# A change to a kernel

A Trainium2 kernel in raw Bass for eight cores. Each change is traced through the code before it is run; then its result is given, and at the end why.

## The inputs

From the reference program:

~~~python
D_MODEL = 2048
BATCH = 4
SEQ = 2048
DEPTH = 1
DEC_BATCH = 128
DEC_SEQ = 1
RWKV_HEADS = 16
HEAD_SIZE = 64
RWKV_WIDTH = RWKV_HEADS * HEAD_SIZE
LORA_RANK = 64
LRU_WIDTH = 1024
LRU_BLOCKS = 16
LRU_BLOCK = LRU_WIDTH // LRU_BLOCKS
CONV_W = 4
LRU_C = 8.0
SHIFT_W = 3 * RWKV_WIDTH + 2 * LORA_RANK
IN_W = SHIFT_W + RWKV_WIDTH + 2 * LRU_WIDTH + 2 * D_MODEL
RMS_EPS = 1e-6
GN_EPS = 1e-5 * HEAD_SIZE
def setup_inputs(seed: int = 0) -> dict:
    key = jax.random.key(seed)
    ks = jax.random.split(key, 32)
    f32 = jnp.float32
    L = DEPTH
    def nrm(k, shape, scale):
        return jax.random.normal(k, shape, f32) * scale
    a_c = jax.random.uniform(ks[26], (L, LRU_WIDTH), f32, minval=0.9, maxval=0.999)
    a_base = a_c ** (1.0 / LRU_C)
    lru_lambda = jnp.log(a_base) - jnp.log1p(-a_base)
    return {
        "x_prompt": nrm(ks[0], (BATCH, SEQ, D_MODEL), 1.0),
        "x_sample": nrm(ks[1], (DEC_BATCH, DEC_SEQ, D_MODEL), 1.0),
        "state_shift": nrm(ks[2], (L, DEC_BATCH, SHIFT_W), 1.0),
        "state_wkv": nrm(ks[3], (L, DEC_BATCH, RWKV_HEADS, HEAD_SIZE, HEAD_SIZE), 0.3),
        "state_conv": nrm(ks[4], (L, DEC_BATCH, CONV_W - 1, LRU_WIDTH), 1.0),
        "state_lru": nrm(ks[5], (L, DEC_BATCH, LRU_WIDTH), 0.5),
        "norm_g": 1.0 + nrm(ks[6], (L, D_MODEL), 0.02),
        "w_in": nrm(ks[7], (L, D_MODEL, IN_W), D_MODEL ** -0.5),
        "rwkv_mu": jax.random.uniform(ks[8], (L, SHIFT_W), f32),
        "w_decay0": jax.random.uniform(ks[9], (L, RWKV_WIDTH), f32, minval=-5.0, maxval=-0.5),
        "w_decay_up": nrm(ks[10], (L, LORA_RANK, RWKV_WIDTH), 0.5 * LORA_RANK ** -0.5),
        "w_iclr0": nrm(ks[11], (L, RWKV_WIDTH), 0.3),
        "w_iclr_up": nrm(ks[12], (L, LORA_RANK, RWKV_WIDTH), LORA_RANK ** -0.5),
        "k_k": 0.85 + nrm(ks[13], (L, RWKV_WIDTH), 0.05),
        "k_a": 1.0 + nrm(ks[14], (L, RWKV_WIDTH), 0.05),
        "r_k": nrm(ks[15], (L, RWKV_HEADS, HEAD_SIZE), 0.1),
        "ln_x_g": 1.0 + nrm(ks[16], (L, RWKV_WIDTH), 0.02),
        "ln_x_b": nrm(ks[17], (L, RWKV_WIDTH), 0.02),
        "w_out_rwkv": nrm(ks[18], (L, RWKV_WIDTH, D_MODEL), RWKV_WIDTH ** -0.5),
        "conv_w": nrm(ks[19], (L, CONV_W, LRU_WIDTH), CONV_W ** -0.5),
        "conv_b": nrm(ks[20], (L, LRU_WIDTH), 0.02),
        "lru_gx_w": nrm(ks[21], (L, LRU_BLOCKS, LRU_BLOCK, LRU_BLOCK), LRU_BLOCK ** -0.5),
        "lru_gx_b": nrm(ks[22], (L, LRU_WIDTH), 0.02),
        "lru_ga_w": nrm(ks[23], (L, LRU_BLOCKS, LRU_BLOCK, LRU_BLOCK), LRU_BLOCK ** -0.5),
        "lru_ga_b": nrm(ks[24], (L, LRU_WIDTH), 0.02),
        "lru_lambda": lru_lambda,
        "w_out_lru": nrm(ks[25], (L, LRU_WIDTH, D_MODEL), LRU_WIDTH ** -0.5),
        "w_out": nrm(ks[27], (L, D_MODEL, D_MODEL), D_MODEL ** -0.5),
        "final_norm_g": 1.0 + nrm(ks[28], (D_MODEL,), 0.02),
    }
~~~

## The kernel

This version passes the check below. Parts that the changes do not touch are left out, as marked.

~~~python
import numpy as np
import concourse.bass as bass
import concourse.mybir as mybir
from concourse.bass_utils import run_bass_kernel_spmd
F32 = mybir.dt.float32
BF16 = mybir.dt.bfloat16
AF = mybir.ActivationFunctionType
ALU = mybir.AluOpType
AX = mybir.AxisListType
NCORES = 8
D = 2048
CW = 1024
INW = 10368
SHW = 3200
PT = 512
NS = 16
NCOL = PT + NS
NCH = 8
G0, MU0, WD0, WI0, KK0, KA0, RK0, LG0, LB0, CW0, CB0, GXB0, GAB0, LAM0, NPV = (
    0, 16, 41, 49, 57, 65, 73, 81, 89, 97, 129, 137, 145, 153, 161)
DSC = 0.6065306597126334
ROWS = [slice(0, 64), slice(64, 128)]
FULL = [False, False, True, True]
SAMP = [False, False, False, True]
RINGS = {"z": [0, 1], "m": [3, 4], "p": [2, 5, 6], "c": [7], "mz": [0, 1, 2], "my": [4, 5, 6], "ms": [3, 7]}
NW = 6
NWO = 11
TILES = [8, 0, 1, 2, 3, 4, 5, 6, 7]
def unit(n):
    return n // 16 * 2 + n % 2, n % 16 // 2
class Plan:
    def __init__(self):
        self.steps = []
        self.bank = {}
        self.fills = [0] * 8
        self.turn = dict.fromkeys(RINGS, 0)
        self.blocks = []
        self.block = {}
        self.last = []
        self.num = {}
        self.count = {}
        self.held = {}
    def fix(self, key, b):
        self.bank.setdefault(key, []).append((b, self.fills[b]))
        self.fills[b] += 1
    def take(self, key, name, n=1, until=None):
        for _ in range(n):
# ... lines 48 to 57 left out
            self.fix(key, b)
    def use(self, name, where, key):
        if name not in self.block:
            self.block[name] = len(self.blocks)
            self.blocks.append((name, where))
            self.last.append(key)
        self.last[self.block[name]] = key
# ... lines 65 to 83 left out
        elif k in ("xt", "xts", "st", "tk", "am", "y1", "lx", "ly", "wv", "ta", "pp", "rt", "y"):
# ... lines 85 to 87 left out
        elif k in ("kks", "bos", "pm", "pv"):
# ... lines 89 to 98 left out
        elif k in ("mz", "my"):
# ... lines 100 to 105 left out
        elif k == "fo":
            for cg in range(4):
                self.fix(st, self.num[st] % 2 * 4 + cg)
        self.steps.append(st)
WEIGHT = {"z": 2, "rg": 2, "lz": 2, "lg": 2, "h": 1.5, "g": 1.5, "y": 2, "kks": 2, "bos": 2, "pm": 3, "pv": 3, "lora": 1,
          "sb": 3}
LANES = {"z": (-2.0, -1.64), "e": (-1.55, -1.06), "t": (-1.03, -0.04), "h": (-0.2, 0.94), "p": (1.21, 1.88),
         "lz": (-0.23, 0.0), "lc": (0.34, 0.45), "le": (0.53, 0.64), "lg": (0.6, 0.87)}
def lane(steps, name, n):
    first, last = LANES[name]
    w = [0 if st[0] in ("sh", "rs", "lc", "lo") else WEIGHT.get(st[0], 1) for st in steps]
    out, done, mid = [], 0, first
    for st, v in zip(steps, w):
        mid = first + (last - first) * (done + v / 2) / max(sum(w), 1) if v else mid
        out.append((n + mid, st))
        done += v
    return out
def quarters(*key):
    return [key + (q,) for q in range(4)]
def unit_steps(n):
    p, hp = unit(n)
    full = FULL[p]
# ... lines 128 to 145 left out
        t += [("rt", p, hp)]
        h += [("y", p, hp), ("ye", p, hp)]
        if SAMP[p]:
            b += [("sb", p, hp, i) for i in range(5)] + [("sy", p, hp)]
        b += [("pm", p, hp)] + quarters("rg", p, hp)
        b += [("rs", p, hp), ("pv", p, hp), ("pn", p, hp), ("po", p, hp)]
    out = lane(z, "z", n) + lane(e, "e", n) + lane(t, "t", n) + lane(h, "h", n) + lane(b, "p", n)
    out += lane(quarters("lz", p, hp) + [("lc", p, hp)], "lz", n) + lane([("lgate", p, hp)], "lc", n)
    out += lane([("la", p, hp), ("lh", p, hp)], "le", n)
    return out + (lane(quarters("lg", p, hp) + [("lo", p, hp)], "lg", n) if full else [])
def xstage(p):
    return [("x", p, t) for t in range(4)] + [("xt", p, k) for k in range(16)]
def planned():
    plan = Plan()
    z0 = LANES["z"][0]
    rows = [(-9 + i / 32, st) for i, st in enumerate(xstage(0) + [("z24", 0)])]
    rows += [(z0 + i / 32, st) for i, st in enumerate(xstage(1) + [("z24", 1)] + [("st", i) for i in range(5)])]
    xs = xstage(2) + xstage(3) + [("x", 3, 4), ("xts", 3)]
    rows += [(1 + 12 * i / len(xs), st) for i, st in enumerate(xs)]
    rows += [(13.6, ("z24", 2)), (13.9, ("z24", 3))]
    for n in range(32):
        rows += unit_steps(n)
    out = [st for _, st in sorted(rows, key=lambda row: row[0])] + [("fence",)]
    for j in range(16):
        out += [("mz", j, 0), ("mz", j, 1), ("my", j, 0), ("my", j, 1)]
        if j:
            out.append(("ot", j - 1))
    out += [("fo", t) for t in TILES]
    for st in out:
        plan.add(*st)
    return plan
def build():
    nc = bass.Bass("TRN2", target_bir_lowering=False)
    plan = planned()
    pe, act, dve, pool, sp = nc.tensor, nc.scalar, nc.vector, nc.gpsimd, nc.sync
    def din(name, shape):
        return nc.dram_tensor(name, shape, F32, kind="ExternalInput").ap()
    def dout(name, shape):
        return nc.dram_tensor(name, shape, F32, kind="ExternalOutput").ap()
# ... lines 185 to 192 left out
    w_in = din("w_in", [INW // 128, 128, D])
    wdu_d = din("wdu", [64, CW])
    wiu_d = din("wiu", [64, CW])
    worw_d = din("worw", [16, 128, CW])
    wolru_d = din("wolru", [16, 128, CW])
    gxw_d = din("gxw", [16, 64, 64])
    gaw_d = din("gaw", [16, 64, 64])
    wout_d = din("wout", [16, 128, D])
# ... lines 201 to 212 left out
    def sb(name, shape, dt):
        return nc.sbuf_tensor("s_" + name, shape, dt).__enter__()
    pb = [nc.psum_tensor("pb%d" % i, [128, 512], F32).__enter__() for i in range(8)]
# ... lines 216 to 219 left out
    I2 = sb("I2", [128, 64], BF16)
# ... lines 221 to 223 left out
    one = sb("one", [128, 1], F32)
    mask2 = sb("mask2", [128, 2, 64], BF16)
    maskY = sb("maskY", [128, 64], BF16)
# ... lines 227 to 232 left out
    lora_w = sb("lora_w", [128, CW], BF16)
    GXW = sb("GXW", [128, 8, 64], BF16)
    GAW = sb("GAW", [128, 8, 64], BF16)
# ... lines 236 to 248 left out
    SMP2 = sb("SMP", [128, 3, 6, NS], F32)
# ... lines 250 to 252 left out
    SA = sb("SA", [128, NS], F32)
    hlast = sb("hlast", [128, 16, 1], BF16)
    LW = sb("LW", [128, 2 * PT + NS], BF16)
    hTB = sb("hTB", [128, 16, 2 * PT + NS], BF16)
    HA = sb("HA", [128, 16, 2 * PT + NS], BF16)
    hTA = HA
    ORT, OGT = HA[:, 0:8, :], HA[:, 8:16, :]
    HT = [hTA, hTB]
    WB = [sb("WB%d" % i, [128, 16, 128], BF16) for i in range(NW)]
    AN = 25344
    ARENA = sb("ARENA", [128, AN], F32)
    at = [0]
    def carve(nbytes, dt=F32):
        o = at[0]
        at[0] += nbytes // 4
        assert at[0] <= AN, at[0]
        x = ARENA[:, o:o + nbytes // 4]
        return x if dt == F32 else x.bitcast(BF16)
    def blocks(nbytes, *shape):
        x = carve(nbytes, BF16)
        if len(shape) == 2:
            return x.rearrange("p (c l) -> p c l", l=shape[1])
        return x.rearrange("p (w c l) -> p w c l", c=shape[1], l=shape[2])
# ... lines 276 to 279 left out
    YT, SQ, SILp = [carve(NCOL * 4) for _ in range(3)]
    T3 = carve(NS * 64 * 4).rearrange("p (s k) -> p s k", k=64)
    SWt = carve(NS * 64 * 4).rearrange("p (s k) -> p s k", k=64)
    DG = carve(NS * 64 * 2, BF16)
    BONb = [carve(NCOL * 2, BF16) for _ in range(4)]
    RTP = [blocks(1024, NCH, 64) for _ in range(2)]
# ... lines 286 to 288 left out
    RKV = [Rt, Kt, Vt]
    EPt = carve(NCH * 65 * 4).rearrange("p (c l) -> p c l", l=65)
    lru0 = at[0]
    XP, XC, GX, GA, E2t, SG = [carve(NCOL * 4) for _ in range(6)]
    XT1 = ARENA[:, lru0:lru0 + D]
    XS = carve(NS * 4)
    XCB = carve(NCOL * 2, BF16)
    ARP = [blocks(2048, NCH, 128) for _ in range(2)]
    KTP, BTP, VBP = [[blocks(1024, NCH, 64) for _ in range(2)] for _ in range(3)]
    states = at[0]
    TOKP = [blocks(3072, 3, NCH, 64) for _ in range(2)]
    AW = blocks(2048, 2, NCH, 64)
    MSKP = [blocks(2048, 2, NCH, 64) for _ in range(2)]
    MSBP = [blocks(2048, 2, NCH, 64) for _ in range(2)]
    XQ = [blocks(2048, 2, NCH, 64) for _ in range(2)]
    YL = [blocks(1024, NCH, 64) for _ in range(2)]
    TAUP = [blocks(2048, 2, NCH, 64) for _ in range(2)]
    PTP = [blocks(1024, NCH, 64) for _ in range(2)]
    HBP = [blocks((NCH + 1) * 128, NCH + 1, 64) for _ in range(2)]
    HD = [carve(64 * 4) for _ in range(2)]
    STIN = [ARENA[0:NS, states + o:states + o + w] for o, w in ((0, SHW), (SHW, 3072), (SHW + 3072, 1024))]
    at[0] = 0
    MT = carve(16 * (2 * PT + NS) * 2, BF16).rearrange("p (j c) -> p j c", j=16)
    WOB = [[blocks(2048, 8, 128) for _ in range(2)] for _ in range(2)]
    GT = [[carve(PT * 4) for _ in range(2)] + [carve(NS * 4)] for _ in range(2)]
    STG = [carve(PT * 4) for _ in range(2)]
    JUNK = [WOB[q // 2][q % 2].rearrange("p a b -> p (a b)").bitcast(F32) for q in range(4)]
    WOUT = [carve(D * 2, BF16) for _ in range(NWO)]
    hflat = hTB[:].rearrange("p a b -> p (a b)").bitcast(F32)
    OUTB = [hflat[:, i * D:(i + 1) * D] for i in range(3)]
    FG = hflat[:, 3 * D:4 * D]
    def pv(off, i):
        return pvec[:, off + i:off + i + 1]
    def c3(t):
        return t[:, 0:PT].rearrange("p (c l) -> p c l", l=64)
    sems = {}
    def s(name):
        if name not in sems:
            sems[name] = nc.alloc_semaphore(name=name)
        return sems[name]
    def room(key, i=0):
        b, u = plan.bank[key][i]
        return s("done%d" % b), u
    def fill(key, i=0):
        return s("full%d" % plan.bank[key][i][0])
    def filled(key, i=0):
        b, u = plan.bank[key][i]
        return s("full%d" % b), u + 1
    def empty(key, i=0):
        return s("done%d" % plan.bank[key][i][0])
    def emptied(key, i=0):
        b, u = plan.bank[key][i]
        return s("done%d" % b), u + 1
    def num(*st):
        return plan.num[st]
    def ps(key, i=0):
        return pb[plan.bank[key][i][0]]
    def nu(p, hp):
        return p // 2 * 16 + hp * 2 + p % 2
    def fu(p, hp):
        return nu(p, hp) - 16
    def before(p, hp, k):
        return unit(nu(p, hp) - k)
    def ocols(p):
        return slice(p % 2 * PT, p % 2 * PT + width(p))
    def parts(p):
        return [slice(0, PT), slice(PT, NCOL)] if SAMP[p] else [slice(0, PT)]
    def width(p):
        return NCOL if SAMP[p] else PT
    def plan_am(p, hp, x):
        return [("am", p, hp, x, g) for g in (range(2) if FULL[p] else range(1))]
    def wslot(k):
        return WB[k % NW]
    def cols(p):
        return slice(p % 2 * PT, p % 2 * PT + PT)
    def program_pool():
        pool.memset(ident_f[:], 0.0).then_inc(s("pset"), 1)
        pool.wait_ge(s("pset"), 1)
        pool.affine_select(out=ident_f[:], in_=ident_f[:], pattern=[[-1, 128]], compare_op=ALU.not_equal, fill=1.0,
                           base=0, channel_multiplier=1).then_inc(s("ident"), 1)
        for k, (name, where) in enumerate(plan.blocks):
            if k == 4:
                pool.dma_start(out=lora_w[0:64, :], in_=wdu_d[:, :]).then_inc(s("ld_lw"), 16)
                pool.dma_start(out=lora_w[64:128, :], in_=wiu_d[:, :]).then_inc(s("ld_lw2"), 16)
                for h2 in range(2):
                    o = slice(h2 * 64, (h2 + 1) * 64)
                    pool.dma_start(out=GXW[o, :, :], in_=gxw_d.rearrange("(hb h2) i j -> h2 i hb j", h2=2)[h2]).then_inc(s("ld_gx%d" % h2), 16)
                    pool.dma_start(out=GAW[o, :, :], in_=gaw_d.rearrange("(hb h2) i j -> h2 i hb j", h2=2)[h2]).then_inc(s("ld_ga%d" % h2), 16)
                pool.memset(mask2[:], 1.0).then_inc(s("pset"), 1)
                pool.memset(maskY[:], 1.0).then_inc(s("pset"), 1)
                pool.wait_ge(s("pset"), 3)
                pool.affine_select(out=mask2[0:64, 0, :], in_=mask2[0:64, 0, :], pattern=[[1, 64]], compare_op=ALU.is_gt, fill=0.0,
                                   base=0, channel_multiplier=-1)
                pool.affine_select(out=mask2[0:64, 1, :], in_=mask2[0:64, 1, :], pattern=[[1, 64]], compare_op=ALU.is_ge, fill=0.0,
                                   base=0, channel_multiplier=-1)
                pool.affine_select(out=maskY[0:64, :], in_=maskY[0:64, :], pattern=[[-1, 64]], compare_op=ALU.is_gt, fill=0.0,
                                   base=0, channel_multiplier=1).then_inc(s("pset"), 1)
                pool.wait_ge(s("pset"), 4)
                pool.dma_start(out=mask2[64:128, :, :], in_=mask2[0:64, :, :]).then_inc(s("masks"), 16)
                pool.dma_start(out=maskY[64:128, :], in_=maskY[0:64, :]).then_inc(s("masksY"), 16)
            if k >= NW:
                pool.wait_ge(*filled(plan.last[k - NW], -1))
            pool.dma_start(out=wslot(k)[:].rearrange("p a b -> p (a b)"), in_=w_in[where]).then_inc(s("wb%d" % (k % NW)), 16)
            if name[0] == "mz":
                j, i = name[1:]
                if j < 2:
                    pool.wait_ge(s("fence"), 3)
                else:
                    pool.wait_ge(*filled(("my", j - 2, i), -1))
                pool.dma_start(out=WOB[j % 2][i].rearrange("p a b -> p (a b)"), in_=(worw_d, wolru_d)[i][j]).then_inc(
                    s("ab%d%d" % (j % 2, i)), 16)
                if i and 2 <= j < 2 + NWO:
                    pool.dma_start(out=WOUT[j - 2], in_=wout_d[j - 2]).then_inc(s("ld_wo"), 16)
        for j in range(NWO, 16):
            k = len(plan.blocks) + j - NWO
            pool.wait_ge(*filled(plan.last[k - NW], -1))
            pool.dma_start(out=wslot(k)[:].rearrange("p a b -> p (a b)"), in_=wout_d[j]).then_inc(s("wb%d" % (k % NW)), 16)
    xload, used = {}, [0, 0]
    for st in plan.steps:
        if st[0] == "x":
            b = st[2] % 2 if st[1] < 2 else 0
            xload[st] = (b, used[b])
            used[b] += 1
    STP = [(0, 0, 16), (0, 16, 9), (1, 0, 16), (1, 16, 8), (2, 0, 8)]
    OT = [[(shcP[0][:], 25), (hcar[:], 8)], [(convc[:, q, :], 8) for q in range(3)]]
# ... lines 414 to 416 left out
    def ot_dst(i):
        if i < 11:
            g = (i - 4) * 512
            return o_shs[:, g:min(g + 512, SHW)]
        g = (i - 11) % 2 * 512
        return o_lrus[:, g:g + 512] if i < 13 else o_convs[:, 2, g:g + 512]
# ... lines 423 to 426 left out
    def out_load(i):
        t = TILES[i]
        if t < 8:
            sp.dma_start(out=OUTB[i % 3], in_=xrows[2 + t // 4][t % 4 * 128:(t % 4 + 1) * 128, :]).then_inc(
                s("ld_ob%d" % (i % 3)), 16)
        else:
            sp.dma_start(out=OUTB[i % 3][0:NS, :], in_=xs_d[:, :]).then_inc(s("ld_ob%d" % (i % 3)), 16)
    def program_sp():
        sp.dma_start(out=pvec[:], in_=pvec_d[:, :]).then_inc(s("ld_pvec"), 16)
        sp.dma_start(out=flag[:], in_=flag_d[:, :]).then_inc(s("ld_flag"), 16)
        for st in plan.steps:
# ... lines 438 to 457 left out
            elif k == "sb" and st[3] == 0:
                hp = st[2]
                if hp:
                    sp.wait_ge(s("o_wkvs"), 16 * hp)
                    sp.wait_ge(s("sy"), hp)
                else:
                    sp.wait_ge(*emptied(("xts", 3)))
                sp.dma_start(out=SWt, in_=swkv_d.rearrange("s (hp h2) v k -> hp (h2 v) s k", h2=2)[hp]).then_inc(
                    s("ld_swt"), 16)
            elif k == "sy":
                hp = st[2]
                sp.wait_ge(s("sw2"), hp + 1)
                sp.dma_start(out=o_wkvs.rearrange("s (hp h2) v k -> hp (h2 v) s k", h2=2)[hp], in_=SWt).then_inc(
                    s("o_wkvs"), 16)
            elif k == "ot":
# ... lines 473 to 490 left out
            elif k == "fo":
                i, t = num(*st), st[1]
                if i == 0:
                    sp.wait_ge(*filled(("mz", 15, 1), -1))
                    sp.dma_start(out=FG, in_=fng_d.partition_broadcast(128)).then_inc(s("ld_fg"), 16)
                    for ii in range(3):
# ... lines 497 to 515 left out
    def program_pe():
        def ready(name):
            kb = plan.block[name]
            pe.wait_ge(s("wb%d" % (kb % NW)), 16 * (kb // NW + 1))
            return wslot(kb)
        def samples(key, i, wt, rhs, kcs=16):
            pe.wait_ge(*room(key, i))
            for kc in range(kcs):
                x = pe.matmul(ps(key, i)[:, 0:NS], lhsT=wt[:, kc, :], rhs=rhs[:, kc, 2 * PT:2 * PT + NS], start=(kc == 0),
                              stop=(kc == kcs - 1))
            x.then_inc(fill(key, i), 1)
        def head_sums(key, p, src, mat):
            for i, c in enumerate(parts(p)):
                pe.wait_ge(*room(key, i))
                pe.matmul(ps(key, i)[:, 0:c.stop - c.start], lhsT=mat[:], rhs=src[:, c], start=True,
                          stop=True).then_inc(fill(key, i), 1)
        def both(n=NCH, first=0):
            return [(ch, ROWS[h2]) for ch in range(first, first + n) for h2 in range(2)]
        pe.wait_ge(s("setup"), 1)
        for st in plan.steps:
# ... lines 536 to 540 left out
            AR, KT, BT, VB, TOK, MSK, MSB, TAU, PT_, RT, HB = [x[u] for x in (
# ... lines 542 to 828 left out
    def program_act():
# ... lines 830 to 834 left out
        for st in plan.steps:
# ... lines 836 to 886 left out
            elif k == "lora":
                hp = st[2]
                i = 0
                for dst, off in ((CL, WD0), (AI, WI0)):
                    for c in parts(p):
# ... lines 892 to 896 left out
                        act.activation(out=dst[:, c], in_=ps(st, i)[:, 0:c.stop - c.start], func=AF.Sigmoid,
                                       bias=pv(off, hp)).then_inc(empty(st, i), 1)
                        i += 1
            elif k == "kk":
                hp = st[2]
                act.wait_ge(s("shd"), num("sh", p, hp, 1) + 1)
                act.activation(out=T2[:, 0:ncol], in_=Kt[:, 0:ncol], func=AF.Square, scale=pv(KK0, hp)).then_inc(
                    s("sq"), 1)
            elif k == "kkr":
                act.wait_ge(*emptied(("kks", p, st[2]), -1))
                act.wait_ge(*emptied(("kks", p, st[2])))
                act.activation(out=T2[:, 0:ncol], in_=T2[:, 0:ncol], func=AF.Ln).then_inc(s("rs1"), 1)
                act.wait_ge(s("rs1"), n + 1)
                act.activation(out=T2[:, 0:ncol], in_=T2[:, 0:ncol], func=AF.Exp, scale=-0.5).then_inc(s("rs"), 1)
            elif k == "av":
                hp = st[2]
                for i in range(len(plan.bank[("lora", p, hp)])):
                    act.wait_ge(*emptied(("lora", p, hp), i))
                act.activation(out=KM[:, 0:ncol], in_=AI[:, 0:ncol], func=AF.Identity, scale=pv(KA0, hp),
                               bias=omka[:, hp:hp + 1]).then_inc(s("t1"), 1)
            elif k == "ex":
                act.wait_ge(s("scan"), n + 1)
                act.activation(out=EPt[:, :, 1:65], in_=c3(CL), func=AF.Exp, scale=-DSC).then_inc(s("ep"), 1)
                act.wait_ge(s("ep"), n + 1)
                act.activation(out=CL[:, 0:PT], in_=CL[:, 0:PT], func=AF.Exp, scale=DSC).then_inc(s("ex"), 1)
            elif k == "b2":
                hp = st[2]
# ... lines 924 to 927 left out
                if samp:
                    SMP = SMP2[:, hp % 3]
                    if hp >= 3:
                        act.wait_ge(s("sy"), hp - 2)
                    act.wait_ge(s("km"), n + 1)
                    act.wait_ge(s("bv"), n + 1)
                    act.wait_ge(s("shd"), num("sh", p, hp, 2) + 1)
                    for i, t_ in enumerate((T2, AI, KM, Rt, Vt)):
                        act.copy(out=SMP[:, i, :], in_=t_[:, PT:NCOL])
                    act.activation(out=SMP[:, 5, :], in_=CL[:, PT:NCOL], func=AF.Exp, scale=-DSC).then_inc(s("smp"), 1)
            elif k == "tk" and st[3] == 0:
                act.wait_ge(*filled(st))
# ... lines 940 to 961 left out
            elif k == "h0":
# ... lines 963 to 973 left out
                act.wait_ge(s("dl"), n + 1)
                act.activation(out=HD[0][:], in_=Hf[:, hp, :], func=AF.Identity, scale=DLtP[n % 3][:, 0:1]).then_inc(
                    s("hd"), 1)
            elif k == "h" and st[3] < 7:
                hp, ch = st[2:]
                act.wait_ge(s("hf"), 7 * n + ch + 1)
                act.activation(out=HD[(ch + 1) % 2][:], in_=Hf[:, hp, :], func=AF.Identity,
                               scale=DLtP[n % 3][:, ch + 1:ch + 2]).then_inc(s("hd"), 1)
            elif k == "ye":
                f = fu(p, st[2])
# ... lines 984 to 986 left out
            elif k == "pm":
                f = fu(p, st[2])
                act.wait_ge(s("ort"), f)
                for i in range(len(parts(p))):
                    act.wait_ge(*emptied(st, i))
                act.activation(out=SQ[:, 0:ncol], in_=YT[:, 0:ncol], func=AF.Square).then_inc(s("p1"), 1)
            elif k == "pv":
                f = fu(p, st[2])
                for i, c in enumerate(parts(p)):
                    act.wait_ge(*filled(st, i))
                    act.activation(out=SQ[:, c], in_=ps(st, i)[:, 0:c.stop - c.start], func=AF.Ln, scale=1.0 / 64,
                                   bias=geps[:, 0:1]).then_inc(empty(st, i), 1)
                for i in range(len(parts(p))):
                    act.wait_ge(*emptied(st, i))
                act.activation(out=SQ[:, 0:ncol], in_=SQ[:, 0:ncol], func=AF.Exp, scale=-0.5).then_inc(s("px"), 1)
            elif k == "rs":
                key = ("rg",) + st[1:]
                act.wait_ge(s("ort"), fu(p, st[2]))
                for i, c in enumerate(parts(p)):
                    act.wait_ge(*filled(key, i))
                    act.activation(out=SILp[:, c], in_=ps(key, i)[:, 0:c.stop - c.start], func=AF.Silu).then_inc(
                        empty(key, i), 1)
            elif k == "lc":
                lb = st[2]
                if n == 0:
                    act.wait_ge(s("xn"), 8)
                else:
                    act.wait_ge(s("conv"), n)
# ... lines 1015 to 1023 left out
                if samp:
                    act.copy(out=convT[:, lb, 0, :], in_=XS[:, 0:NS])
                act.copy(out=XCB[:, 0:ncol], in_=XC[:, 0:ncol]).then_inc(s("xcb"), 1)
            elif k == "lgate":
                lb = st[2]
# ... lines 1029 to 1031 left out
                for dst, off in ((GX, GXB0), (GA, GAB0)):
                    for c in parts(p):
                        act.wait_ge(*filled(st, i))
                        act.activation(out=dst[:, c], in_=ps(st, i)[:, 0:c.stop - c.start], func=AF.Sigmoid,
                                       bias=pv(off, lb)).then_inc(empty(st, i), 1)
                        i += 1
            elif k == "la":
# ... lines 1039 to 1042 left out
                    act.wait_ge(s("hc"), n)
                if n > 16:
                    act.wait_ge(s("og"), n - 16)
                act.activation(out=E2t[:, 0:ncol], in_=GA[:, 0:ncol], func=AF.Exp, scale=nsp2[:, lb:lb + 1]).then_inc(
                    s("e2"), 1)
                act.wait_ge(s("e2"), n + 1)
                act.activation(out=GA[:, 0:ncol], in_=GA[:, 0:ncol], func=AF.Exp, scale=nsp[:, lb:lb + 1])
                act.activation(out=E2t[:, 0:ncol], in_=E2t[:, 0:ncol], func=AF.Sqrt, scale=-1.0,
                               bias=one[:, 0:1]).then_inc(s("mu"), 1)
            elif k == "lh" and samp:
                lb = st[2]
                act.wait_ge(s("hs"), n + 1)
                act.copy(out=hlruT[:, lb, :], in_=E2t[:, PT:NCOL])
            elif k == "lo":
                if n > 16:
                    act.wait_ge(s("og"), n - 16)
                key = ("lg",) + st[1:]
                for i, c in enumerate(parts(p)):
                    act.wait_ge(*filled(key, i))
                    act.activation(out=SG[:, c], in_=ps(key, i)[:, 0:c.stop - c.start], func=AF.Silu).then_inc(
                        empty(key, i), 1)
            elif k == "mz":
                j, i2 = st[1:]
                for h in range(3):
                    w = PT if h < 2 else NS
                    act.wait_ge(*filled(st, h))
                    if j:
                        act.wait_ge(s("mt"), 3 * (j - 1) + h + 1)
                    act.activation(out=GT[i2][h], in_=ps(st, h)[:, 0:w], func=AF.Sigmoid).then_inc(empty(st, h), 1)
            elif k == "fo":
                i = num(*st)
# ... lines 1074 to 1080 left out
                act.activation(out=tq2[0:m, i % 2:i % 2 + 1], in_=tq1[0:m, i % 2:i % 2 + 1], func=AF.Ln, scale=1.0 / D,
                               bias=xeps[0:m, 0:1]).then_inc(s("fl"), 1)
                act.wait_ge(s("fl"), i + 1)
                act.activation(out=rstd[0:m, i % 2:i % 2 + 1], in_=tq2[0:m, i % 2:i % 2 + 1], func=AF.Exp,
                               scale=-0.5).then_inc(s("fr"), 1)
    def program_dve():
        dve.wait_ge(s("ident"), 1)
# ... lines 1088 to 1122 left out
        for st in plan.steps:
# ... lines 1124 to 1128 left out
            AR, MSK, MSB, HB = ARP[u], MSKP[u], MSBP[u], HBP[u]
            if k == "fence":
                dve.wait_ge(s("o_wkvs"), 16 * 8)
                dve.drain().then_inc(s("fence"), 1)
                dve.wait_ge(s("fence"), 3)
            elif k == "st":
                which, g0, m = STP[st[1]]
# ... lines 1136 to 1151 left out
            elif k == "xts":
                dve.wait_ge(*filled(st))
                dve.tensor_tensor(out=hTB[:, :, 2 * PT:2 * PT + NS],
                                  in0=ps(st)[:].bitcast(BF16)[:, 0:16 * NS].rearrange("p (k s) -> p k s", s=NS),
                                  in1=pvec[:, G0:G0 + 16].unsqueeze(2).broadcast_to([128, 16, NS]), op=ALU.mult).then_inc(
                                      empty(st), 1)
            elif k == "h0" and p == 2:
# ... lines 1159 to 1162 left out
            elif k in ("z24", "sh"):
# ... lines 1164 to 1171 left out
                if k == "sh" and st[3] == 2:
                    VB = VBP[u].rearrange("p c l -> p (c l)")
# ... lines 1174 to 1203 left out
            elif k == "av":
                hp = st[2]
                dve.wait_ge(s("rs"), n + 1)
                dve.scalar_tensor_tensor(out=T2[:, 0:ncol], in0=Kt[:, 0:ncol], scalar=nkk[:, hp:hp + 1],
                                         in1=T2[:, 0:ncol], op0=ALU.mult, op1=ALU.mult).then_inc(s("av"), 1)
                dve.wait_ge(s("t1"), n + 1)
                dve.wait_ge(s("av"), n + 1)
                dve.scalar_tensor_tensor(out=AI[:, 0:ncol], in0=T2[:, 0:ncol], scalar=-1.0, in1=AI[:, 0:ncol],
                                         op0=ALU.mult, op1=ALU.mult).then_inc(s("bv"), 1)
            elif k == "km":
                dve.tensor_tensor(out=KM[:, 0:ncol], in0=Kt[:, 0:ncol], in1=KM[:, 0:ncol], op=ALU.mult).then_inc(
                    s("km"), 1)
            elif k == "bo":
# ... lines 1217 to 1243 left out
            elif k == "am":
# ... lines 1245 to 1247 left out
                if n == 0:
                    dve.wait_ge(s("masks"), 16)
                    dve.wait_ge(s("masksY"), 16)
                if n >= 2 and g == 0:
                    q, h = before(p, st[2], 2)
                    if FULL[q]:
                        dve.wait_ge(*filled(("y", q, h)))
                if full:
                    dve.tensor_tensor(out=dst[:, :, g * 4:(g + 1) * 4, :],
                                      in0=ps(st)[:].rearrange("p (w a m) -> p w a m", w=2, m=64),
                                      in1=mask2[:].unsqueeze(2).broadcast_to([128, 2, 4, 64]), op=ALU.mult).then_inc(empty(st), 1)
                else:
                    dve.tensor_tensor(out=dst[:, 0, :, :], in0=ps(st)[:].rearrange("p (a m) -> p a m", m=64),
                                      in1=mask2[:, 0, :].unsqueeze(1).broadcast_to([128, NCH, 64]), op=ALU.mult).then_inc(empty(st), 1)
            elif k == "y1":
                dve.wait_ge(*filled(st))
                dve.tensor_tensor(out=YL[0], in0=ps(st)[:].rearrange("p (a m) -> p a m", m=64),
                                  in1=maskY[:].unsqueeze(1).broadcast_to([128, NCH, 64]), op=ALU.mult).then_inc(empty(st), 1)
            elif k == "qa":
                for x in plan_am(p, st[2], 1):
                    dve.wait_ge(*emptied(x))
                dve.tensor_tensor(out=XQ[1][:, 1, :, :], in0=MSB[:, 0, :, :],
                                  in1=I2[:].unsqueeze(1).broadcast_to([128, NCH, 64]), op=ALU.add).then_inc(s("qa"), 1)
            elif k == "tk" and st[3] == 1:
                dve.wait_ge(*filled(st))
# ... lines 1273 to 1293 left out
            elif k == "h":
# ... lines 1295 to 1306 left out
                if ch < 7:
                    dve.wait_ge(s("hf"), 7 * n + ch + 1)
                    dve.tensor_copy(out=HB[:, ch + 1, :], in_=Hf[:, hp, :]).then_inc(s("hb"), 1)
            elif k == "sb":
                hp, i5 = st[2:]
                SMP = SMP2[:, hp % 3]
                which = (0, 5, 1, 2, 3)[i5]
                if i5 == 0:
                    dve.wait_ge(s("smp"), hp + 1)
                dve.tensor_tensor(out=DG.rearrange("p (s k) -> p s k", k=64),
                                  in0=I2[:].unsqueeze(1).broadcast_to([128, NS, 64]),
                                  in1=SMP[:, which, :].unsqueeze(2).broadcast_to([128, NS, 64]),
                                  op=ALU.mult).then_inc(s("dg"), 1)
                if i5 == 0:
                    dve.wait_ge(s("ld_swt"), 16 * (hp + 1))
                if i5 == 2:
                    dve.wait_ge(s("sa"), hp + 1)
                if i5 == 4:
                    dve.wait_ge(s("sw2"), hp + 1)
                for hf in range(2):
                    ss = slice(hf * 8, (hf + 1) * 8)
                    x = ps(st, hf)[:, 0:512].rearrange("p (s k) -> p s k", k=64)
                    dve.wait_ge(*filled(st, hf))
                    if i5 in (0, 4):
# ... lines 1331 to 1336 left out
                                          op=ALU.mult).then_inc(empty(st, hf), 1)
                dve.wait_ge(*emptied(st, 1))
                dve.wait_ge(*emptied(st, 0))
                if i5 == 0:
                    dve.tensor_reduce(out=SA[:], in_=T3, axis=AX.X, op=ALU.add).then_inc(s("sa"), 1)
                elif i5 in (2, 3):
                    if i5 == 3:
                        dve.wait_ge(s("sw1"), hp + 1)
                    dve.tensor_tensor(out=SWt, in0=SWt, in1=T3, op=ALU.add).then_inc(s("sw%d" % (i5 - 1)), 1)
                elif i5 == 4:
                    dve.tensor_reduce(out=YT[:, PT:NCOL], in_=T3, axis=AX.X, op=ALU.add).then_inc(s("sy"), 1)
            elif k == "pm":
                for i, c in enumerate(parts(p)):
                    dve.wait_ge(*filled(st, i))
                    dve.tensor_copy(out=YT[:, c], in_=ps(st, i)[:, 0:c.stop - c.start]).then_inc(empty(st, i), 1)
            elif k == "pn":
                hp = st[2]
                f = fu(p, hp)
                dve.wait_ge(s("px"), f + 1)
                dve.scalar_tensor_tensor(out=YT[:, 0:ncol], in0=YT[:, 0:ncol], scalar=pv(LG0, hp), in1=SQ[:, 0:ncol],
                                         op0=ALU.mult, op1=ALU.mult).then_inc(s("yn"), 1)
            elif k == "po":
                hp = st[2]
                f = fu(p, hp)
                dve.wait_ge(s("yn"), f + 1)
                dve.tensor_tensor(out=YT[:, 0:ncol], in0=YT[:, 0:ncol], in1=BONb[n % 4][:, 0:ncol], op=ALU.add).then_inc(
                    s("yb"), 1)
                for i in range(len(parts(p))):
                    dve.wait_ge(*emptied(("rg",) + st[1:], i))
                dve.wait_ge(s("yb"), f + 1)
                dve.scalar_tensor_tensor(out=ORT[:, hp, ocols(p)], in0=YT[:, 0:ncol], scalar=pv(LB0, hp),
                                         in1=SILp[:, 0:ncol], op0=ALU.add, op1=ALU.mult).then_inc(s("ort"), 1)
            elif k == "lc":
                lb = st[2]
# ... lines 1371 to 1407 left out
            elif k == "lh":
                lb = st[2]
                dve.wait_ge(s("mu"), n + 1)
                dve.wait_ge(s("conv"), n + 1)
                dve.tensor_tensor(out=E2t[:, 0:ncol], in0=E2t[:, 0:ncol], in1=GX[:, 0:ncol], op=ALU.mult).then_inc(
                    s("mgx"), 1)
                dve.wait_ge(s("mgx"), n + 1)
                dve.tensor_tensor(out=E2t[:, 0:ncol], in0=E2t[:, 0:ncol], in1=XC[:, 0:ncol], op=ALU.mult).then_inc(
                    s("mxc"), 1)
                dve.wait_ge(s("mxc"), n + 1)
# ... lines 1418 to 1423 left out
                    i = dve.tensor_tensor(out=E2t[:, PT:NCOL], in0=GA[:, PT:NCOL], in1=E2t[:, PT:NCOL], op=ALU.add)
                i.then_inc(s("hs"), 1)
                dve.wait_ge(s("hs"), n + 1)
                dve.tensor_copy(out=hcar[:, lb:lb + 1], in_=E2t[:, PT - 1:PT]).then_inc(s("hc"), 1)
            elif k == "lo":
                lb = st[2]
                for i in range(len(parts(p))):
                    dve.wait_ge(*emptied(("lg",) + st[1:], i))
                dve.wait_ge(s("hs"), n + 1)
                dve.tensor_tensor(out=OGT[:, lb, ocols(p)], in0=E2t[:, 0:ncol], in1=SG[:, 0:ncol], op=ALU.mult).then_inc(
                    s("og"), 1)
            elif k == "my":
                j, i2 = st[1:]
                for h in range(3):
                    w, c = (PT, cols(h)) if h < 2 else (NS, slice(2 * PT, 2 * PT + NS))
                    dve.wait_ge(*filled(st, h))
                    dve.wait_ge(*emptied(("mz", j, i2), h))
                    dve.tensor_tensor(out=GT[i2][h], in0=ps(st, h)[:, 0:w], in1=GT[i2][h], op=ALU.mult).then_inc(
                        empty(st, h), 1)
                    if i2:
                        dve.wait_ge(*emptied(("my", j, 0), h))
                        dve.wait_ge(*emptied(st, h))
                        dve.tensor_tensor(out=MT[:, j, c], in0=GT[0][h], in1=GT[1][h], op=ALU.add).then_inc(s("mt"), 1)
# ... lines 1447 to 1484 left out
_CACHE = {}
def _pvec(inp):
    def colz(v):
        v = np.asarray(v, np.float32).reshape(-1)
        return v.reshape(-1, 128).T
    parts = [colz(inp["norm_g"][0]), colz(inp["rwkv_mu"][0]), colz(inp["w_decay0"][0]), colz(inp["w_iclr0"][0]),
             colz(inp["k_k"][0]), colz(inp["k_a"][0]), colz(inp["r_k"][0]), colz(inp["ln_x_g"][0]),
             colz(inp["ln_x_b"][0]), colz(inp["conv_w"][0]), colz(inp["conv_b"][0]), colz(inp["lru_gx_b"][0]),
             colz(inp["lru_ga_b"][0]), colz(inp["lru_lambda"][0])]
    pv = np.ascontiguousarray(np.concatenate(parts, axis=1), dtype=np.float32)
    assert pv.shape == (128, NPV), pv.shape
    return pv
def _blocks(w, rows, cols):
    w = np.asarray(w, np.float32)
    a, b = w.shape[0] // (rows * 128), w.shape[1] // cols
    w = w.reshape(a, rows, 128, b, cols).transpose(0, 3, 2, 1, 4)
    return np.ascontiguousarray(w.reshape(a, b, 128, rows * cols))
def kernel(**inp):
# ... lines 1503 to 1529 left out
    R = res.results
# ... lines 1531 to 1544 left out
~~~

## The check

Each version is built for the chip and then run in the instruction-level simulator with its race detector on. The run must end, and the outputs must be finite and agree with the reference within bounds. A version can fail by a data race, a semaphore race, a deadlock, NaN or inf, wrong values, a read of memory that it has not written, or a refusal by the build. The simulator fills memory that was never written with NaN and refuses most reads of bytes that still belong to an earlier tile. The race detector takes semaphore waits and drains, with what follows from them, as order. Queue order serves between TensorE's matmuls and transposes, except in the row-tile case below; on another engine it does not order a compute instruction's write after an earlier compute instruction's read, whatever the distance. It also counts as data races, when nothing orders them, two engines on one PSUM bank and 32-partition quadrant, reads included; two matmuls from different row tiles of one tiling mode into one bank and quadrant; and two Pool instructions in which different Q7 cores both read or both write the same 16 partitions, the cores being counted from each operand's start partition. A wait on an engine's compute instruction covers its earlier compute instructions. Most reads of SBUF or PSUM bytes last written under another tensor's name are refused, padding included.

## Change 1, to the kernel above

~~~diff
--- before.py
+++ after.py
@@ -366,43 +366,72 @@
         pool.wait_ge(s("pset"), 1)
         pool.affine_select(out=ident_f[:], in_=ident_f[:], pattern=[[-1, 128]], compare_op=ALU.not_equal, fill=1.0,
                            base=0, channel_multiplier=1).then_inc(s("ident"), 1)
-        for k, (name, where) in enumerate(plan.blocks):
-            if k == 4:
-                pool.dma_start(out=lora_w[0:64, :], in_=wdu_d[:, :]).then_inc(s("ld_lw"), 16)
-                pool.dma_start(out=lora_w[64:128, :], in_=wiu_d[:, :]).then_inc(s("ld_lw2"), 16)
-                for h2 in range(2):
-                    o = slice(h2 * 64, (h2 + 1) * 64)
-                    pool.dma_start(out=GXW[o, :, :], in_=gxw_d.rearrange("(hb h2) i j -> h2 i hb j", h2=2)[h2]).then_inc(s("ld_gx%d" % h2), 16)
-                    pool.dma_start(out=GAW[o, :, :], in_=gaw_d.rearrange("(hb h2) i j -> h2 i hb j", h2=2)[h2]).then_inc(s("ld_ga%d" % h2), 16)
-                pool.memset(mask2[:], 1.0).then_inc(s("pset"), 1)
-                pool.memset(maskY[:], 1.0).then_inc(s("pset"), 1)
-                pool.wait_ge(s("pset"), 3)
-                pool.affine_select(out=mask2[0:64, 0, :], in_=mask2[0:64, 0, :], pattern=[[1, 64]], compare_op=ALU.is_gt, fill=0.0,
-                                   base=0, channel_multiplier=-1)
-                pool.affine_select(out=mask2[0:64, 1, :], in_=mask2[0:64, 1, :], pattern=[[1, 64]], compare_op=ALU.is_ge, fill=0.0,
-                                   base=0, channel_multiplier=-1)
-                pool.affine_select(out=maskY[0:64, :], in_=maskY[0:64, :], pattern=[[-1, 64]], compare_op=ALU.is_gt, fill=0.0,
-                                   base=0, channel_multiplier=1).then_inc(s("pset"), 1)
-                pool.wait_ge(s("pset"), 4)
-                pool.dma_start(out=mask2[64:128, :, :], in_=mask2[0:64, :, :]).then_inc(s("masks"), 16)
-                pool.dma_start(out=maskY[64:128, :], in_=maskY[0:64, :]).then_inc(s("masksY"), 16)
+        def load(k):
             if k >= NW:
                 pool.wait_ge(*filled(plan.last[k - NW], -1))
-            pool.dma_start(out=wslot(k)[:].rearrange("p a b -> p (a b)"), in_=w_in[where]).then_inc(s("wb%d" % (k % NW)), 16)
-            if name[0] == "mz":
-                j, i = name[1:]
-                if j < 2:
-                    pool.wait_ge(s("fence"), 3)
-                else:
+            if k < len(plan.blocks):
+                where = w_in[plan.blocks[k][1]]
+            else:
+                where = wout_d[NWO + k - len(plan.blocks)]
+            pool.dma_start(out=wslot(k)[:].rearrange("p a b -> p (a b)"), in_=where).then_inc(s("wb%d" % (k % NW)), 16)
+        def load_branches(j):
+            for i in range(2):
+                if j >= 2:
                     pool.wait_ge(*filled(("my", j - 2, i), -1))
                 pool.dma_start(out=WOB[j % 2][i].rearrange("p a b -> p (a b)"), in_=(worw_d, wolru_d)[i][j]).then_inc(
                     s("ab%d%d" % (j % 2, i)), 16)
-                if i and 2 <= j < 2 + NWO:
-                    pool.dma_start(out=WOUT[j - 2], in_=wout_d[j - 2]).then_inc(s("ld_wo"), 16)
-        for j in range(NWO, 16):
-            k = len(plan.blocks) + j - NWO
-            pool.wait_ge(*filled(plan.last[k - NW], -1))
-            pool.dma_start(out=wslot(k)[:].rearrange("p a b -> p (a b)"), in_=wout_d[j]).then_inc(s("wb%d" % (k % NW)), 16)
+            if 2 <= j < 2 + NWO:
+                pool.dma_start(out=WOUT[j - 2], in_=wout_d[j - 2]).then_inc(s("ld_wo"), 16)
+        for k in range(4):
+            load(k)
+            pool.dma_start(out=lora_w[0:64, :], in_=wdu_d[:, :]).then_inc(s("ld_lw"), 16)
+            pool.dma_start(out=lora_w[64:128, :], in_=wiu_d[:, :]).then_inc(s("ld_lw2"), 16)
+            for h2 in range(2):
+                o = slice(h2 * 64, (h2 + 1) * 64)
+                pool.dma_start(out=GXW[o, :, :], in_=gxw_d.rearrange("(hb h2) i j -> h2 i hb j", h2=2)[h2]).then_inc(s("ld_gx%d" % h2), 16)
+                pool.dma_start(out=GAW[o, :, :], in_=gaw_d.rearrange("(hb h2) i j -> h2 i hb j", h2=2)[h2]).then_inc(s("ld_ga%d" % h2), 16)
+            pool.memset(mask2[:], 1.0).then_inc(s("pset"), 1)
+            pool.memset(maskY[:], 1.0).then_inc(s("pset"), 1)
+            pool.wait_ge(s("pset"), 3)
+            pool.affine_select(out=mask2[0:64, 0, :], in_=mask2[0:64, 0, :], pattern=[[1, 64]], compare_op=ALU.is_gt, fill=0.0,
+                               base=0, channel_multiplier=-1)
+            pool.affine_select(out=mask2[0:64, 1, :], in_=mask2[0:64, 1, :], pattern=[[1, 64]], compare_op=ALU.is_ge, fill=0.0,
+                               base=0, channel_multiplier=-1)
+            pool.affine_select(out=maskY[0:64, :], in_=maskY[0:64, :], pattern=[[-1, 64]], compare_op=ALU.is_gt, fill=0.0,
+                               base=0, channel_multiplier=1).then_inc(s("pset"), 1)
+            pool.wait_ge(s("pset"), 4)
+            pool.dma_start(out=mask2[64:128, :, :], in_=mask2[0:64, :, :]).then_inc(s("masks"), 16)
+            pool.dma_start(out=maskY[64:128, :], in_=maskY[0:64, :]).then_inc(s("masksY"), 16)
+        for k in range(4, NW):
+            load(k)
+        after = {}
+        for k in range(NW, len(plan.blocks) + 16 - NWO):
+            key = plan.last[k - NW]
+            after.setdefault(key + (3,) if key[0] in ("z", "rg", "lz", "lg") else key, []).append(k)
+        for st in plan.steps:
+            k = st[0]
+            for block in after.get(st, []):
+                load(block)
+            if k == "sb":
+                hp, i5 = st[2:]
+                if i5:
+                    pool.wait_ge(*filled(("sb", 3, hp, i5 - 1), 1))
+                elif hp:
+                    pool.wait_ge(*filled(("sb", 3, hp - 1, 4), 1))
+                else:
+                    pool.wait_ge(*emptied(("xts", 3)))
+                if i5 == 0:
+                    pool.wait_ge(s("smp"), hp + 1)
+                pool.tensor_tensor(out=DG.rearrange("p (s k) -> p s k", k=64),
+                                   in0=I2[:].unsqueeze(1).broadcast_to([128, NS, 64]),
+                                   in1=SMP2[:, hp % 3, (0, 5, 1, 2, 3)[i5], :].unsqueeze(2).broadcast_to([128, NS, 64]),
+                                   op=ALU.mult).then_inc(s("dg"), 1)
+            elif k == "fence":
+                pool.wait_ge(s("fence"), 3)
+                load_branches(0)
+                load_branches(1)
+            elif k == "my" and st[2] == 1 and st[1] < 14:
+                load_branches(st[1] + 2)
     xload, used = {}, [0, 0]
     for st in plan.steps:
         if st[0] == "x":
@@ -1004,8 +1033,8 @@
                 act.wait_ge(s("ort"), fu(p, st[2]))
                 for i, c in enumerate(parts(p)):
                     act.wait_ge(*filled(key, i))
-                    act.activation(out=SILp[:, c], in_=ps(key, i)[:, 0:c.stop - c.start], func=AF.Silu).then_inc(
-                        empty(key, i), 1)
+                    x = act.activation(out=SILp[:, c], in_=ps(key, i)[:, 0:c.stop - c.start], func=AF.Sigmoid)
+                x.then_inc(s("sil"), 1)
             elif k == "lc":
                 lb = st[2]
                 if n == 0:
@@ -1046,9 +1075,11 @@
                 act.activation(out=E2t[:, 0:ncol], in_=GA[:, 0:ncol], func=AF.Exp, scale=nsp2[:, lb:lb + 1]).then_inc(
                     s("e2"), 1)
                 act.wait_ge(s("e2"), n + 1)
+                act.activation(out=E2t[:, 0:ncol], in_=E2t[:, 0:ncol], func=AF.Ln, scale=-1.0,
+                               bias=one[:, 0:1]).then_inc(s("e2l"), 1)
                 act.activation(out=GA[:, 0:ncol], in_=GA[:, 0:ncol], func=AF.Exp, scale=nsp[:, lb:lb + 1])
-                act.activation(out=E2t[:, 0:ncol], in_=E2t[:, 0:ncol], func=AF.Sqrt, scale=-1.0,
-                               bias=one[:, 0:1]).then_inc(s("mu"), 1)
+                act.wait_ge(s("e2l"), n + 1)
+                act.activation(out=E2t[:, 0:ncol], in_=E2t[:, 0:ncol], func=AF.Exp, scale=0.5).then_inc(s("mu"), 1)
             elif k == "lh" and samp:
                 lb = st[2]
                 act.wait_ge(s("hs"), n + 1)
@@ -1059,8 +1090,8 @@
                 key = ("lg",) + st[1:]
                 for i, c in enumerate(parts(p)):
                     act.wait_ge(*filled(key, i))
-                    act.activation(out=SG[:, c], in_=ps(key, i)[:, 0:c.stop - c.start], func=AF.Silu).then_inc(
-                        empty(key, i), 1)
+                    x = act.activation(out=SG[:, c], in_=ps(key, i)[:, 0:c.stop - c.start], func=AF.Sigmoid)
+                x.then_inc(s("sg"), 1)
             elif k == "mz":
                 j, i2 = st[1:]
                 for h in range(3):
@@ -1310,13 +1341,6 @@
             elif k == "sb":
                 hp, i5 = st[2:]
                 SMP = SMP2[:, hp % 3]
-                which = (0, 5, 1, 2, 3)[i5]
-                if i5 == 0:
-                    dve.wait_ge(s("smp"), hp + 1)
-                dve.tensor_tensor(out=DG.rearrange("p (s k) -> p s k", k=64),
-                                  in0=I2[:].unsqueeze(1).broadcast_to([128, NS, 64]),
-                                  in1=SMP[:, which, :].unsqueeze(2).broadcast_to([128, NS, 64]),
-                                  op=ALU.mult).then_inc(s("dg"), 1)
                 if i5 == 0:
                     dve.wait_ge(s("ld_swt"), 16 * (hp + 1))
                 if i5 == 2:
@@ -1355,6 +1379,12 @@
                 dve.wait_ge(s("px"), f + 1)
                 dve.scalar_tensor_tensor(out=YT[:, 0:ncol], in0=YT[:, 0:ncol], scalar=pv(LG0, hp), in1=SQ[:, 0:ncol],
                                          op0=ALU.mult, op1=ALU.mult).then_inc(s("yn"), 1)
+            elif k == "rs":
+                key = ("rg",) + st[1:]
+                dve.wait_ge(s("sil"), fu(p, st[2]) + 1)
+                for i, c in enumerate(parts(p)):
+                    dve.tensor_tensor(out=SILp[:, c], in0=ps(key, i)[:, 0:c.stop - c.start], in1=SILp[:, c],
+                                      op=ALU.mult).then_inc(empty(key, i), 1)
             elif k == "po":
                 hp = st[2]
                 f = fu(p, hp)
@@ -1427,8 +1457,13 @@
                 dve.tensor_copy(out=hcar[:, lb:lb + 1], in_=E2t[:, PT - 1:PT]).then_inc(s("hc"), 1)
             elif k == "lo":
                 lb = st[2]
+                key = ("lg",) + st[1:]
+                dve.wait_ge(s("sg"), n - 16 + 1)
+                for i, c in enumerate(parts(p)):
+                    dve.tensor_tensor(out=SG[:, c], in0=ps(key, i)[:, 0:c.stop - c.start], in1=SG[:, c],
+                                      op=ALU.mult).then_inc(empty(key, i), 1)
                 for i in range(len(parts(p))):
-                    dve.wait_ge(*emptied(("lg",) + st[1:], i))
+                    dve.wait_ge(*emptied(key, i))
                 dve.wait_ge(s("hs"), n + 1)
                 dve.tensor_tensor(out=OGT[:, lb, ocols(p)], in0=E2t[:, 0:ncol], in1=SG[:, 0:ncol], op=ALU.mult).then_inc(
                     s("og"), 1)
~~~

### Trace

1. The diff, hunk by hunk.
 - Hunk 1, `program_pool`: adds helpers `load` and `load_branches`. The set-up of `lora_w`, `GXW`, `GAW`, `mask2` and `maskY` (semaphores `ld_lw`, `ld_lw2`, `ld_gx*`, `ld_ga*`, `pset`, `masks`, `masksY`) is placed after `load(k)`. Weight loads now follow `plan.steps` through the dict `after`, and the DG product of `sb` moves to Pool.
 - Hunk 2, ACT `rs`: Silu becomes Sigmoid into `SILp`, with increment `sil` instead of the bank's `done`.
 - Hunk 3, ACT `la`: Sqrt becomes Ln, then Exp at scale 0.5, with new semaphore `e2l`.
 - Hunk 4, ACT `lo`: Sigmoid into `SG`, increment `sg`.
 - Hunk 5, DVE `sb`: removes the DG product and the wait on `smp`.
 - Hunk 6, DVE: new `rs` branch, rg bank times `SILp`, which frees the bank.
 - Hunk 7, DVE `lo`: lg bank times `SG`, which frees the bank.

2. Hunk 1, where the set-up stands. The code has `for k in range(4):` at eight columns, then `load(k)` at twelve, then `pool.dma_start(out=lora_w[0:64, :], ...)` also at twelve, and so on down to `pool.dma_start(out=maskY[64:128, :], ...)` at twelve. The next line at eight columns is `for k in range(4, NW):`. Does the set-up run once, as under `if k == 4:` before? By indentation it is in the loop body, so it runs for k = 0, 1, 2 and 3.

3. Trip k = 0. `load(0)` has k < NW = 6, so it has no wait and issues the DMA into WB0. The two halves of `lora_w`, two `GXW` and two `GAW` DMAs follow, each incrementing its semaphore by 16. `pset` stands at 1 from the `ident_f` memset; the two memsets bring it to 3, and `wait_ge(s("pset"), 3)` holds for them. The third affine_select brings it to 4, which is waited for. Two DMAs then copy partitions 0-63 of `mask2` and `maskY` to 64-127, incrementing `masks` and `masksY`. Pool waits on neither.

4. Trip k = 1. `load(1)` again has no wait. Then `lora_w[0:64, :]` is written by a second DMA from the same source with no wait on `ld_lw` anywhere on Pool. The Trainium skill's DMA page says that two DMAs through the same engine are not ordered, and that only the completion semaphore gives an order. So two DMA writes of the same bytes are unordered. The same holds for `lora_w[64:128]`, `GXW` and `GAW`.

5. Further in trip 1, `pool.memset(mask2[:], 1.0)` writes all 128 partitions. Trip 0's DMA still reads `mask2[0:64]` and writes `mask2[64:128]`. Could the wait on `pset` order these? It counts only Pool's own memsets and selects; `masks` is the DMA's semaphore, and Pool never waits for it. So memset against DMA is unordered too, both a write after a read and a write after a write. Even a detector that took one queue's DMAs as ordered would meet this pair.

6. `pset` in trip 1: it stands at 4, and `wait_ge(s("pset"), 3)` passes at once. The selects then read `mask2[0:64]` without any wait on the new memset. By trips 2 and 3 the thresholds 3 and 4 mean nothing. Equal bytes land in the lora and gate tables every time, but a mask read in the midst of a refill is possible.

7. Do the semaphores fail too? `ld_lw` receives 16 four times, up to 64, and `masks` likewise; DVE's `dve.wait_ge(s("masks"), 16)` can be met by increments of different DMAs in flight. That is a semaphore race as well, but its wait lies at DVE's `am`, n = 0, well into the steps, whereas the second `lora_w` write comes near the head of Pool's program. The consumer of `ld_lw` is in lines left out.

8. The rest of hunk 1: is a load lost through `after`? Its keys come from `plan.last`; `use` stores whatever key `add` hands it, and `add` is partly left out, so whether every key equals a step (the appended `(3,)` matches `quarters`) is not visible. The tail k runs to `len(plan.blocks) + 5`, and `wout_d[NWO + k - len(plan.blocks)]` covers 11 to 15: right.

9. DG on Pool: `tensor_tensor` on SBUF operands, bf16 out, is legal, with no PSUM operand. Before rewriting DG, Pool waits `filled(("sb", 3, hp, i5 - 1), 1)`, PE's last read of the previous product; the first trip waits `emptied(("xts", 3))`, as SP's SWt load does. `smp` is waited at i5 == 0. The DVE wait on `smp` that left is replaced by the chain `filled(st, hf)`, provided that PE waits on `dg`, whose lines are left out. I2 is a set-up product ahead of ACT's work that leads to `smp`; that set-up is in lines left out.

10. Hunks 2 and 6. ACT writes SILp per part; `x.then_inc(s("sil"), 1)` is on the last, which covers the earlier one. DVE waits `fu + 1`, multiplies each part in place and increments `done`. `po` waits `emptied(("rg",) + ..., i)` for both. ACT's next overwrite of SILp waits `ort`. The bank is read by ACT first, then by DVE behind `sil`, so they do not meet on it. One PSUM input only: legal.

11. Hunks 4 and 7 have the same form: `sg` counts from n = 16, the first full unit, giving threshold 1, and n = 31 gives 16. ACT's `og` wait guards SG. Closed.

12. Hunk 3: Ln waits on `e2`; the GA Exp writes GA after `e2` covers the first Exp's read of it; the last Exp waits `e2l` at n + 1. Ln of 1 - a² is finite for a below 1, which the `a_c` range from 0.9 to 0.999 and a sigmoid gate give. Sqrt is replaced by an equal formula.

13. Weighing: the repeated set-up is certain on every schedule, because no wait at all separates trips 0 and 1. First met is the second DMA write of `lora_w`, or the memset of `mask2` against the copy in flight; both are unordered accesses to the same SBUF bytes. The semaphore race on the multiplied increments ranks after them. The forecast is a data race.

Verdict before the run: it fails with a data race (chance of passing: 4 in 100).

### Result

The version failed with a data race.

~~~text
RaceCondition: Single-core race (core 0)
WRITE(s_lora_w) without proper synchronization with prior op WRITE(s_lora_w) that updates ld_lw to 16, but this WRITE only waited on ld_lw >= 0. Both are SDMA packets (numbered per (queue, engine) ring, over the whole run, in the order their producers registered them): prior is packets on SWDGE queue 0 (qPoolDynamic) engines 0,1,2,3,4,5,6,7,8,9,10,11,12,13,14,15 (#1 on engine 0); current is packets on SWDGE queue 0 (qPoolDynamic) engines 0,1,2,3,4,5,6,7,8,9,10,11,12,13,14,15 (#10 on engine 0): same ring (engine 0), but no packet from #1 up to (not including) #10 carries DMB or WB, and a bit on [cut]
Prior Instruction I-49 :  PL DMACopy out=[dt.bfloat16@s_lora_w_set:[[1024, 64], [1, 1024]]] in=[dt.float32@wdu_set:[[1024, 64], [1, 1024]]] queue=qPoolDynamic mode=Copy oob_is_err=True cce_op=AluOpType.bypass single_packet=False ant_dge_precooked=False  update:S[ld_lw]+=16
Current Instruction I-65 :  PL DMACopy out=[dt.bfloat16@s_lora_w_set:[[1024, 64], [1, 1024]]] in=[dt.float32@wdu_set:[[1024, 64], [1, 1024]]] queue=qPoolDynamic mode=Copy oob_is_err=True cce_op=AluOpType.bypass single_packet=False ant_dge_precooked=False  update:S[ld_lw]+=16
~~~

## Trying a fix

Step 4 found this fault: `lora_w[0:64, :]` is written by I-49 and again by I-65, both on qPoolDynamic, the second waiting only for `ld_lw >= 0`. The message is cut after the ring note. A repair must issue the set-up once, between `load(3)` and `load(4)`.

~~~diff
--- before.py
+++ after.py
@@ -383,6 +383,8 @@
             if 2 <= j < 2 + NWO:
                 pool.dma_start(out=WOUT[j - 2], in_=wout_d[j - 2]).then_inc(s("ld_wo"), 16)
-        for k in range(4):
+        for k in range(NW):
             load(k)
+            if k != 3:
+                continue
             pool.dma_start(out=lora_w[0:64, :], in_=wdu_d[:, :]).then_inc(s("ld_lw"), 16)
             pool.dma_start(out=lora_w[64:128, :], in_=wiu_d[:, :]).then_inc(s("ld_lw2"), 16)
@@ -403,6 +405,4 @@
             pool.dma_start(out=mask2[64:128, :, :], in_=mask2[0:64, :, :]).then_inc(s("masks"), 16)
             pool.dma_start(out=maskY[64:128, :], in_=maskY[0:64, :]).then_inc(s("masksY"), 16)
-        for k in range(4, NW):
-            load(k)
         after = {}
         for k in range(NW, len(plan.blocks) + 16 - NWO):
~~~

Only trip 3 reaches the set-up, so each table gets one DMA, `pset` ends at 4, and `masks` and `masksY` end at 16. Loads 0 to 5 keep their order. Risks that the first fault may have hidden are the keys of `after`, the left-out PE wait on `dg` now raised by Pool, and the order of I2 before Pool's product. The visible chains close, so a pass is likely. Chance of passing: 82 in 100.

The patched version failed with a data race.

~~~text
RaceCondition: Single-core race (core 0)
WRITE(s_ARENA) without proper synchronization with prior op READ(s_ARENA) which is DVE instruction #2280, but this WRITE is only synchronized with DVE instructions through #2279.
Prior Instruction I-36924 : DVE TensorTensor out=[dt.float32@s_ARENA_set+2608:[[25344, 128], [1, 1024]]] in=[dt.float32@s_ARENA_set+2608:[[25344, 128], [1, 1024]], dt.float32@s_ARENA_set+1584:[[25344, 128], [1, 1024]]] op=AluOpType.add  update:S[sw1]++1
Current Instruction I-36926 : DVE TensorTensor out=[dt.float32@s_ARENA_set+1584:[[25344, 128], [1, 512]]] in=[dt.float32@pb6_set:[[512, 128], [1, 512]], dt.float32@s_SMP_set+160:[[288, 128], [1, 8], [0, 64]]] op=AluOpType.mult  update:S[done6]++1
~~~

### A second try, on top of the first

The first fault is gone; the message shows another that it hid, against step 9. In `sb` at i5 == 2, I-36924 adds T3 (`s_ARENA` from 1584) to SWt (2608) and increments `sw1`. At i5 == 3, I-36926 rewrites T3's first half from pb6, while its synchronization reaches only DVE #2279 and the add is #2280. Before change 1, DVE issued the DG product after that add; likely PE's left-out wait on `dg` then made `filled(st, hf)` cover the add. Deleting the product cut this, and `wait_ge(s("sw1"), hp + 1)` stands after both T3 writes. That wait must precede them. At the other passes `ld_swt`, `sa` and `sw2` already stand ahead of the halves, and the i5 == 1 pass follows waits on both i5 == 0 halves.

~~~diff
--- before.py
+++ after.py
@@ -1346,4 +1346,6 @@
                 if i5 == 2:
                     dve.wait_ge(s("sa"), hp + 1)
+                if i5 == 3:
+                    dve.wait_ge(s("sw1"), hp + 1)
                 if i5 == 4:
                     dve.wait_ge(s("sw2"), hp + 1)
@@ -1365,6 +1367,4 @@
                     dve.tensor_reduce(out=SA[:], in_=T3, axis=AX.X, op=ALU.add).then_inc(s("sa"), 1)
                 elif i5 in (2, 3):
-                    if i5 == 3:
-                        dve.wait_ge(s("sw1"), hp + 1)
                     dve.tensor_tensor(out=SWt, in0=SWt, in1=T3, op=ALU.add).then_inc(s("sw%d" % (i5 - 1)), 1)
                 elif i5 == 4:
~~~

The moved wait covers the i5 == 2 add before either half of T3 is rewritten, and still precedes the i5 == 3 add into SWt. Its increment comes from an earlier DVE instruction, so it cannot deadlock. T3 at i5 == 0 is guarded through `sy`, SP and `ld_swt`. What remains is another order that only the old `dg` increment gave, perhaps in left-out lines, and the untested Sigmoid products; a pass is still likelier. Chance of passing: 80 in 100.

The patched version passed the check.

The run confirms both tries together; the patched version was not run on a chip. The moved `sw1` wait cures the second fault: T3's halves are rewritten only after the add has read them. That PE's wait on `dg` gave the old order remains a guess at left-out lines. The first forecast said "each table gets one DMA", but `lora_w`, `GXW` and `GAW` each get two, one per half; its "visible chains close" was false at `sw1`. Its "must" was too strict: for the first fault it is enough that the set-up run once, and the place between `load(3)` and `load(4)` keeps the order from before the change.

## Why change 1 failed

The rule for the first fault comes from the DMA page of the Trainium skill and from the message alike: a shared queue and ring do not order two DMAs' writes; a wait for the completion count does. Before the change, `if k == 4:` let the set-up run once, so no second write existed to be ordered.

The second fault follows the check's rule that queue order on an engine other than TensorE does not order a compute instruction's write after an earlier compute instruction's read. A wait that covers the reading instruction, or a drain, has to come before the first overwriting instruction; a wait between that overwrite and a later use comes too late.

On a chip the repeated `lora_w` copies write equal bytes. The repeated `pool.memset(mask2[:], 1.0)`, however, is unordered against the earlier DMA that copies `mask2[0:64]` into partitions 64-127, and against any reader that passed `dve.wait_ge(s("masks"), 16)`. A wrong mask is possible there (not run).

The trace in hindsight. The forecast was right, by the true cause of the first message. Steps 2 to 4 decided it and hold.

Step 9 followed the moved product's own operands, DG and `smp`, and did not ask what order the product's `dg` increment had given to other DVE instructions; the second fault most likely lay there, though PE's wait on `dg` is not printed. In step 8 the bound `len(plan.blocks) + 5` is exclusive: the last k is `len(plan.blocks) + 4`, which gives `wout_d[15]`. Step 8 left `add` open; the patched version passes with the keys of `after` unchanged.

To carry over. When set-up code is moved into or next to a loop, check by indentation how often it runs, and whether a wait on the completion semaphore separates repeated DMA writes of one buffer. When an instruction moves to another engine, check also which earlier instructions of its old engine its increment had covered.
